# Two transformer layers with split-precision matmuls, attention, feed-forward and pooled mixing

A Trainium2 kernel in raw Bass, and a series of changes to it. Each change is traced through the code, then its result is given.

Each engine has a `Queue` that records closures together with semaphore waits, and `finish` replays the queues inside one `nc.Block()`. A queued instruction returns a token (semaphore, count) unless `quiet` queued it, and `Slots` hands out PSUM banks and SBUF slots with the tokens of their last users. Weights arrive in `RAW` by DMA, are split into high and low F32R halves, and `mm3` forms a product from three matmuls. `attend` is a software pipeline: at step n it scores unit n, transposes unit n - `LAG` into a `PT` slot, and multiplies by the values in two parts one and two steps later, with side work from `fill` in between. The group-norm squares of `kind_a` gather in `SQSA`, which shares its bytes with row 0 of `GR`, so that gain row may be loaded only when the sum has been read.

## The inputs

The reference program's inputs, by name, type and shape:

~~~text
x: float32 [1, 512, 1024]
norm_mix_pre: float32 [1, 1024]
w_in: float32 [1, 1024, 1536]
q_norm_a: float32 [1, 64]
k_norm_a: float32 [1, 64]
sink_b: float32 [1, 8]
group_norm_a: float32 [1, 512]
group_norm_b: float32 [1, 512]
w_out: float32 [1, 1024, 1024]
norm_mix_post: float32 [1, 1024]
norm_ffn_pre: float32 [1, 1024]
w_gate: float32 [1, 1024, 2816]
w_up: float32 [1, 1024, 2816]
w_down: float32 [1, 2816, 1024]
norm_ffn_post: float32 [1, 1024]
norm1_g_2: float32 [1, 1024]
w_in_2: float32 [1, 1024, 2056]
b_forget_2: float32 [1, 8]
w_pool_2: float32 [1, 4, 128, 128]
pool_scale_2: float32 [1, 512]
w_out_2: float32 [1, 1024, 1024]
norm2_g_2: float32 [1, 1024]
w_gate_2: float32 [1, 1024, 2816]
w_up_2: float32 [1, 1024, 2816]
w_down_2: float32 [1, 2816, 1024]
final_g_2: float32 [1024]
~~~

## The kernel

This version passes the check below. Parts that the changes do not touch are left out, as marked.

~~~python
import concourse.bass as bass
from concourse import mybir
from contextlib import ExitStack
F32 = mybir.dt.float32
F32R = mybir.dt.float32r
ALU = mybir.AluOpType
ACT = mybir.ActivationFunctionType
AX = mybir.AxisListType
D, S, NT, KD = 1024, 512, 4, 8
HD = 64
FC = 22
EPS = 1e-6
NEG = -1e30
SBUF0 = 16512
O_XN, O_GR, O_ID, O_IDR, O_SM = 0, 16384, 24576, 25088, 25600
O_RAW, RAW_N, RAW_B = 27648, 3, 4160
O_SPL, SPL_N, SPL_B = O_RAW + RAW_N * RAW_B, 4, 8320
O_H = O_SPL + SPL_N * SPL_B
O_Z = O_H + 32768
Z_B = 212832 - O_Z
C_GMIX, C_GN, C_PS, C_SINK, C_BF, C_SEL, C_M, C_QG, C_KG, C_N = 0, 8, 16, 20, 28, 36, 44, 52, 116, 184
class Sem:
    def __init__(self, name, handle):
        self.name, self.handle, self.n = name, handle, 0
class Queue:
    def __init__(self):
        self.items, self.seen, self.sem = [], {}, None
    def wait(self, *after):
        for t in after:
            if t is None:
                continue
            if isinstance(t, list):
                self.wait(*t)
                continue
            sem, n = t
            if self.seen.get(sem.name, 0) < n:
                self.seen[sem.name] = n
                self.items.append((None, sem.handle, n))
    def __call__(self, fn, *after):
        self.wait(*after)
        self.sem.n += 1
        self.items.append((fn, self.sem.handle, 1))
        return (self.sem, self.sem.n)
    def quiet(self, fn, *after):
        self.wait(*after)
        self.items.append((fn, None, 0))
    def dma(self, out, in_, sem, *after):
        self.wait(*after)
        sem.n += 16
        self.items.append((lambda e: e.dma_start(out, in_), sem.handle, 16))
        return (sem, sem.n)
    def last(self):
        return (self.sem, self.sem.n) if self.sem.n else None
    def run(self, eng):
        for fn, sem, n in self.items:
            if fn is None:
                eng.wait_ge(sem, n)
            elif sem is None:
                fn(eng)
            else:
                fn(eng).then_inc(sem, n)
class Slots:
    def __init__(self, slots):
        self.free = [(s, []) for s in slots]
    def take(self):
        return self.free.pop(0)
    def give(self, slot, *tokens):
        self.free.append((slot, list(tokens)))
def build_kernel(nc, a, out, stop=None, dump=None):
    ctx = ExitStack()
    def at(name, shape, dtype, off):
        return nc.alloc_sbuf_tensor_at(name, shape, dtype, offset=SBUF0 + off)
    def sem(name):
        return Sem(name, ctx.enter_context(nc.semaphore(name)))
    with ctx:
        sp, pe, dve, act, pool = Queue(), Queue(), Queue(), Queue(), Queue()
        queues = dict(pe=pe, dve=dve, act=act, pool=pool)
        def phase(name):
            for k, q in queues.items():
                q.sem = sem(f"{k}_{name}")
        marks = {}
        def now():
            return [q.last() for q in queues.values()]
        XN = at("XN", [128, NT, D], F32, O_XN)
        GR = at("GR", [128, 2, D], F32, O_GR)
        IDF = at("IDF", [128, 128], F32, O_ID)
        IDR = at("IDR", [128, 128], F32R, O_IDR)
        SMC = at("SMC", [128, C_N], F32, O_SM)
        WRK = at("WRK", [128, 512 - C_N], F32, O_SM + 4 * C_N)
        RAW = at("RAW", [128, RAW_N, RAW_B // 4], F32, O_RAW)
        SPL = at("SPL", [128, SPL_N, 2, SPL_B // 8], F32R, O_SPL)
        HT = at("HT", [128, KD, 2, S], F32R, O_H)
        def z(name, shape, dtype, off):
            n = 4
            for s in shape[1:]:
                n *= s
            assert off % 32 == 0 and off + n <= Z_B, (name, off, n, Z_B)
            return at(name, shape, dtype, O_Z + off)
        PS = ctx.enter_context(nc.psum_tensor("PS", [128, 8 * 512], F32))
        def bank(b, n=512, o=0):
            return PS[:, b * 512 + o:b * 512 + o + n]
        banks = Slots(range(8))
        wcol = [0]
        def work(n):
            c = wcol[0]
            wcol[0] += n
            assert wcol[0] <= 512 - C_N, wcol
            return WRK[:, c:c + n]
        def f(x):
            return x.bitcast(F32)
        def mm(out_, lhsT, rhs, start, stop):
            return lambda e: e.matmul(out_, lhsT, rhs, start=start, stop=stop, skip_group_check=True)
        def mm3(out_, l, r, start, stop, after=(), signal=False):
            (lh, ll), (rh, rl) = l, r
            pe.quiet(mm(out_, lh, rh, start, False), *after)
            pe.quiet(mm(out_, lh, rl, False, False))
            last = mm(out_, ll, rh, False, stop)
            return pe(last) if signal else pe.quiet(last)
        def a_copy(o, i, *after, scale=None):
            if scale is None:
                return act(lambda e: e.activation(o, i, ACT.Copy), *after)
            return act(lambda e: e.activation(o, i, ACT.Copy, scale=scale), *after)
        def a_fn(o, i, func, *after, **kw):
            return act(lambda e: e.activation(o, i, func, **kw), *after)
        def tt(q, o, x, y, op, *after):
            return q(lambda e: e.tensor_tensor(o, x, y, op), *after)
        def ts(q, o, x, s1, s2, op0, op1, *after):
            if s2 is None:
                return q(lambda e: e.tensor_scalar(o, x, s1, None, op0), *after)
            return q(lambda e: e.tensor_scalar(o, x, s1, s2, op0, op1), *after)
        def stt(o, x, s, y, op0, op1, *after):
            return dve(lambda e: e.scalar_tensor_tensor(o, x, s, y, op0, op1), *after)
        def copy(q, o, i, *after):
            return q(lambda e: e.tensor_copy(o, i), *after)
        def zero(q, o, *after):
            return q(lambda e: e.memset(o.bitcast(F32), 0.0), *after)
        o_sem = [sem(f"out{i}") for i in range(2 * NT)]
        def finish(loc=None):
            if loc is not None:
                for n, (name, ap) in enumerate(dump.items()):
                    sp.dma(out[name], ap(loc), o_sem[n], now())
            for s in o_sem:
                sp.wait((s, s.n))
            with nc.Block() as block:
                block.sync(sp.run)
                block.tensor(pe.run)
                block.vector(dve.run)
                block.scalar(act.run)
                block.gpsimd(pool.run)
        class Slot:
            def __init__(self, hi, lo, free=None):
                self.hi, self.lo, self.free, self.busy = hi, lo, free, False
        ring = [Slot(SPL[:, n, 0, :], SPL[:, n, 1, :]) for n in range(SPL_N)]
        units, turn_of = [], [0]
        def plan(src, n, slots=None):
            first = len(units)
            for i in range(src.shape[0]):
                if slots is None:
                    slot = ring[turn_of[0] % SPL_N]
                    turn_of[0] += 1
# ... lines 161 to 165 left out
        raw_free = [None] * RAW_N
        loaded, ready, wstate = {}, {}, dict(load=0, split=0)
        def w_load():
            i = wstate["load"]
# ... lines 170 to 173 left out
            r = i % RAW_N
            loaded[i] = sp.dma(RAW[:, r, 0:n], src, raw_sem[r], raw_free[r])
        def w_split():
            i = wstate["split"]
# ... lines 178 to 191 left out
        def w_pieces(n_parts=4):
            u = {}
            def hi_():
                i = wstate["split"]
                assert i < len(units) and not units[i][2].busy and not wstate.get("open")
                wstate["split"], wstate["open"] = i + 1, True
                _, n, slot = units[i]
                slot.busy = True
                raw = RAW[:, i % RAW_N, 0:n]
                u.update(i=i, n=n, slot=slot, raw=raw, t=[a_copy(slot.hi[:, 0:n], raw, loaded[i], slot.free)])
            def lo_(p):
                w = u["n"] // n_parts
                c, slot = slice(p * w, (p + 1) * w), u["slot"]
                u["t"].append(tt(pool, slot.lo[:, c], u["raw"][:, c], f(slot.hi[:, c]), ALU.subtract,
                                 loaded[u["i"]], u["t"][0], slot.free))
                if p == n_parts - 1:
                    raw_free[u["i"] % RAW_N] = ready[u["i"]] = u["t"]
                    wstate["open"] = False
                    w_load()
            return [hi_] + [lambda p=p: lo_(p) for p in range(n_parts)]
        def w_get(i):
            while wstate["split"] <= i:
                assert w_split(), (i, wstate)
            return (units[i][2].hi, units[i][2].lo), ready[i]
        def w_done(i, tok, pump=True):
            units[i][2].busy, units[i][2].free = False, tok
            if pump:
                w_split()
        Z_QB, Z_KA, Z_KB, Z_VA, Z_VB, Z_QA = 0, 16384, 24576, 32768, 43008, 53248
        Z_PT, Z_P, Z_MSK, Z_SQ = 69632, 94208, 102400, 103936
        Z_XD, Z_ED = 8192, 40960
        XO = [z(f"XO{n}", [128, 2, 1024], F32R, o) for n, o in enumerate((Z_QA, Z_QA + 8192, Z_KA, Z_VA))]
        XD = [z(f"XD{n}", [128, 2, 1024], F32R, Z_XD + 8192 * n) for n in range(4)]
# ... lines 225 to 227 left out
        U_IN = plan(a["w1a"], 512)
        plan(a["w1"], 1024)
        U_OUT = plan(a["wo1"][0:4], 1024)
        plan(a["wo1"][4:8], 1024, xo)
        U_GU = plan(a["wgu1"], 1024)
        def plan_down(w):
            first = plan(w[0:14], 1024)
            plan(w[14:18], 1024, xd)
            plan(w[18:22], 1024)
            return first
        U_DN = plan_down(a["wd1"])
        U_FU = plan(a["wfu"], 1040)
        U_V = plan(a["wv"], 1024)
        U_QK = plan(a["wqk"], 1024)
        U_BAND = plan(a["band"], 1024)
        U_WP = plan(a["wpool"], 512)
# ... lines 244 to 246 left out
        def cut(pair, o, n):
            return pair[0][:, o:o + n], pair[1][:, o:o + n]
        def ht(k, o, n):
            return HT[:, k, 0, o:o + n], HT[:, k, 1, o:o + n]
        phase("p1")
        XT = z("XT", [128, KD, S], F32, Z_PT)
# ... lines 253 to 257 left out
        def load_xt(n, ks):
            t = sp.dma(XT[:, ks, :], a["xT"][:, ks, :], xt_sem[n])
            for k in range(ks.start, ks.stop):
                t_xt[k] = t
# ... lines 262 to 269 left out
        QA = z("QA", [128, 8, S], F32R, Z_QA)
        QB = z("QB", [128, 8, S], F32R, Z_QB)
        QBf = z("QBf", [128, 8, S], F32, Z_QB)
        KA = z("KA", [128, 2, 2, S], F32R, Z_KA)
        KB = z("KB", [128, 2, 2, S], F32R, Z_KB)
        VA = z("VA", [128, NT, 2, 320], F32R, Z_VA)
        VB = z("VB", [128, NT, 2, 320], F32R, Z_VB)
        MSK = z("MSK", [128, 384], F32, Z_MSK)
        SQ = z("SQ", [128, S], F32, Z_SQ)
        TABA = z("TABA", [128, 2, NT, HD], F32, 86016)
        TG = z("TG", [128, 4, NT, HD], F32, 88064)
        TMP = [z("TMP0", [128, 3, S], F32, 92160), z("TMP1", [128, 3, S], F32, Z_PT),
               z("TMP2", [128, 3, S], F32, Z_PT + 6144)]
        ST = [z("ST0", [128, 8, 128], F32R, 98304), z("ST1", [128, 8, 128], F32R, Z_PT + 12288)]
        STB = at("STB", [128, 8, 128], F32R, O_H + 6 * 4096)
        TABB = at("TABB", [128, 2, NT, HD], F32, O_GR + 4096)
        TB2 = at("TB2", [128, S], F32, O_GR + 6144)
        JUNK = GR[:, 0, :]
        MH = work(8)
        ONE = work(2)
# ... lines 290 to 292 left out
        def rsqrt(o, x, n, *after):
            return tt(pool, o, x, MH[:, 0:n], ALU.pow, t_mh, *after)
# ... lines 295 to 387 left out
        def tile(i):
            return slice(i * 128, (i + 1) * 128)
# ... lines 390 to 398 left out
        def kv_norm():
# ... lines 400 to 402 left out
            T, KR = TMP[s], TMP[s2][:, 0:2, :].rearrange("p a (i n) -> p (a i) n", n=256)
# ... lines 404 to 451 left out
        def kv_turn(i):
            st, t_s = kv_part[i]
            t, (t_ka[i], t_kb[i]) = turn_halves(ST[st], t_s, [KA[:, :, :, tile(i)].rearrange("p h s t -> p (h s) t"),
                                                              KB[:, :, :, tile(i)].rearrange("p h s t -> p (h s) t")],
                                                (act, act))
            stage.give(st, t)
# ... lines 458 to 484 left out
        def round_heads(R, dst, t_r, t_S):
            th = a_copy(dst[:, :, 0:HD], R, t_r, t_S)
            return [th, tt(dve, dst[:, :, HD:128], R, f(dst[:, :, 0:HD]), ALU.subtract, th, t_S)]
# ... lines 488 to 511 left out
        def q_a_turn(i):
            st, t_s = qa_part[i]
            t, t_qa[i] = turn_halves(ST[st], t_s, [QA[:, 0:4, tile(i)], QA[:, 4:8, tile(i)]], (act, dve))
            stage.give(st, t)
        def q_b_raw():
            for i in range(NT):
                t_qb[i] = a_copy(QBf[:, 0:4, tile(i)], bank(b3[i][0]).rearrange("p (c d) -> p c d", d=128),
                                 t_c3[i], t_rx8, scale=rx8[:, i:i + 1])
                banks.give(b3[i][0], t_qb[i])
# ... lines 521 to 548 left out
        LAG = 3
        def zero_blocks(places, keys, *after):
            out_ = []
            for h in (0, 1):
                ks = [set(keys(2 * h)), set(keys(2 * h + 1))]
                js = sorted(ks[0] | ks[1])
                for q in (0, 1):
                    for j in js:
                        if j not in ks[q]:
                            out_ += [zero(pool, x[:, :, j - js[0], q * 128:(q + 1) * 128], *after) for x in places[h]]
            return out_
        def attend(unit, P, fill):
            n_units = len(unit)
            st = [dict() for _ in unit]
            ot = {}
            def span(kind, h):
                ks = [j for i in (2 * h, 2 * h + 1) for j in kind["keys"](i)]
                return min(ks), max(ks) + 1
            def step_scores(u):
                kind, p, h, e, i = unit[u]
                mask, sink = kind.get("mask"), kind.get("sink")
                d = st[u]
                n = 128 * len(kind["keys"](i))
                b, free = banks.take()
                t_s = kind["scores"](p, e, i, bank(b, n), free)
                (cols, cfree), (ps, pfree) = ring5.take(), p_slots.take()
                nm, den, rd = (cols[:, c:c + 1] for c in range(3))
                pt = P[:, ps, 0:n]
                if sink is not None:
                    t_sk = copy(pool, P[:, ps, n:n + 1], sink(2 * p + e), pfree, t_nsink)
                if mask is None:
                    t_m = dve(lambda e_: e_.tensor_reduce(nm, bank(b, n), AX.X, ALU.max, negate=True), t_s, cfree)
                    src = bank(b, n)
                else:
                    m, t_mask = mask(i)
                    init = 3e38 if sink is None else nsink[:, 2 * p + e:2 * p + e + 1]
                    t_m = dve(lambda e_: e_.tensor_tensor_reduce(pt, bank(b, n), m, -1.0, init, ALU.add, ALU.min, nm),
                              t_s, cfree, pfree, t_mask, t_nsink)
                    banks.give(b, t_m)
                    src = pt
                if sink is not None:
                    src, t_m = P[:, ps, 0:n + 1], [t_m, t_sk]
                d.update(cols=cols, ps=ps, pt=pt, n=n, src=src, t_m=t_m, nm=nm, den=den, rd=rd, pfree=pfree, b=b)
            def step_exp(u):
                kind, p, h, e, i = unit[u]
                d = st[u]
                nm, den, src = d["nm"], d["den"], d["src"]
                if kind.get("mask") is None:
                    d["e"] = a_fn(d["pt"], src, ACT.Exp, d["t_m"], d["pfree"], bias=nm, accum_out=den)
                    banks.give(d["b"], d["e"])
                else:
                    d["e"] = a_fn(src, src, ACT.Exp, d["t_m"], bias=nm, scale=-1.0, accum_out=den)
# ... lines 601 to 606 left out
            def step_turn(u):
                kind, p, h, e, i = unit[u]
                d = st[u]
                ks = kind["keys"](i)
                j0, j1 = span(kind, h)
                if i % 2 == 0:
                    d["pt_slot"] = kind["pt"][h].take()
                else:
                    d["pt_slot"] = st[u - 1]["pt_slot"]
                PT, free = d["pt_slot"]
                b, bfree = banks.take()
                for c in range(len(ks)):
                    fn = (lambda c: lambda e_: e_.transpose(bank(b, 128, c * 128), d["pt"][:, c * 128:(c + 1) * 128],
                                                            IDF[:, :]))(c)
                    if c == len(ks) - 1:
                        t = pe(fn, d["p"], bfree, t_idf)
                    else:
                        pe.quiet(fn, d["p"], bfree, t_idf)
                p_slots.give(d["ps"], t)
                q = (i % 2) * 128
                dst = lambda hl: PT[:, hl, ks[0] - j0:ks[-1] + 1 - j0, q:q + 128]
                blocks = bank(b, d["n"]).rearrange("p (c d) -> p c d", d=128)
                th = a_copy(dst(0), blocks, t, free)
                tl = tt(dve, dst(1), blocks, f(dst(0)), ALU.subtract, th, free)
                banks.give(b, tl)
                d["t"] = [th, tl]
            def step_pv(u, part):
                kind, p, h, e, i = unit[u]
                j0, j1 = span(kind, h)
                PT = st[u]["pt_slot"][0]
                js = list(range(j0, j1))
                cut_ = (len(js) + 1) // 2
                mine = js[:cut_] if part == 0 else js[cut_:]
                if h == 0 and e == 0 and part == 0:
                    ot[0] = banks.take()
                ob, free = ot[0]
                for j in mine:
                    first = h == 0 and e == 0 and j == j0
                    last = j == j1 - 1
                    t = mm3(bank(ob, 256, h * 256), kind["values"](p, e, j),
                            (PT[:, 0, j - j0, :], PT[:, 1, j - j0, :]), first, last and h == 1 and e == 1,
                            after=[free, st[u]["t"], st[u - 1]["t"], kind["t_v"]], signal=last)
                if part == 1:
                    kind["pt"][h].give(PT, t, st[u]["pt_slot"][1])
                    if h == 1 and e == 1:
                        banks.give(ob, *kind["done"](p, bank(ob), t))
            for n in range(n_units + LAG + 3):
                if n < n_units:
                    step_scores(n)
                if 0 <= n - 1 < n_units:
                    step_norm(n - 1)
                for fn in fill.get(n, ()):
                    fn()
                if 0 <= n - LAG < n_units:
                    step_turn(n - LAG)
                if n < n_units:
                    step_exp(n)
                for lag, part in ((LAG + 1, 0), (LAG + 2, 1)):
                    u = n - lag
                    if 0 <= u < n_units and unit[u][4] % 2 == 1:
                        step_pv(u, part)
        def pairs(kind):
            return [(kind, p, h, e, i) for p in range(4) for h in (0, 1) for e in (0, 1) for i in (2 * h, 2 * h + 1)]
        def mt(k):
            return HT[:, k, 0, :], HT[:, k, 1, :]
        t_mt = [None] * 8
        SQSA = at("SQSA", [128, S], F32, O_GR)
        SQSB = z("SQSB", [128, S], F32, Z_VA + 8192)
        def group_norm_chunk(k0, sqs, sq_state, t_free):
            def done(p, ob, t):
                k = k0 + p
                g = SMC[:, C_GN + k:C_GN + k + 1]
                hi, lo = mt(k)
                th = a_copy(hi, ob, t, t_free, scale=g)
                t_sq = a_fn(sqs if p == 0 else SQ[:, :], ob, ACT.Square, t, sq_state["free"], sq_state.get("sq"))
                tl = stt(lo, ob, g, f(hi), ALU.mult, ALU.subtract, th, t_sq, t_free)
                if p == 0:
                    sq_state["t"] = t_sq
                else:
                    sq_state["t"] = sq_state["sq"] = tt(pool, sqs, sqs, SQ[:, :], ALU.add, t_sq, sq_state["t"])
                t_mt[k] = [th, tl]
                return t_sq, tl
            return done
        def group_rstd(r, sqs, sq_state):
            b, free = banks.take()
            for i in range(NT):
                t = pe(mm(bank(b, 1, i), sqs[:, tile(i)], ONE[:, 0:1], i == 0, i == NT - 1), sq_state["t"], free, t_one)
            t = ts(dve, r, bank(b, 4), 1.0 / 512, EPS, ALU.mult, ALU.add, t)
            banks.give(b, t)
            return rsqrt(r, r, 4, t)
        def qk_scores(Q, K, keys, t_q, t_k):
            def scores(p, e, i, o, free):
                ks = keys(i)
                kk = slice(ks[0] * 128, ks[-1] * 128 + 128)
                q = Q[:, 2 * p + e, tile(i)]
                pe.quiet(mm(o, q, K[:, p // 2, 0, kk], True, False), free, t_q[i], [t_k[j] for j in ks])
                return pe(mm(o, q, K[:, p // 2, 1, kk], False, True))
            return scores
        t_tb2, rope_t = [None], {}
        def rope_piece(i, n):
            v = lambda x: x.rearrange("p c (h d) -> p c h d", d=HD)
            tb = TB2[:, :].rearrange("p (c d) -> p c d", c=4)
            if n < 4:
                c = slice(2 * (n % 2), 2 * (n % 2) + 2)
                src, dst = QBf[:, c, tile(i)], QBf[:, 4 + c.start:4 + c.stop, tile(i)]
            if n < 2:
                co = TABB[:, 0, i, :].unsqueeze(1).unsqueeze(1).to_broadcast([128, 2, 2, HD])
                rope_t[i, n] = tt(pool, v(dst), v(src), co, ALU.mult, t_qb[i], t_tabb)
            elif n < 4:
                c2 = slice(0, 4)
                x, y = ((0, 32), (32, 0))[n - 2]
                si = TABB[:, 1, i, x:x + 32].unsqueeze(1).unsqueeze(1).to_broadcast([128, 4, 2, 32])
                rope_t[i, n] = tt(pool, v(tb)[:, :, :, x:x + 32], v(QBf[:, c2, tile(i)])[:, :, :, y:y + 32], si,
                                  ALU.mult, t_qb[i], t_tb2[0], t_tabb)
            else:
                c = slice(2 * (n - 4), 2 * (n - 4) + 2)
                dst = QBf[:, 4 + c.start:4 + c.stop, tile(i)]
                rope_t[i, n] = tt(pool, dst, dst, tb[:, c, :], ALU.add, [rope_t[i, m] for m in range(4)])
                if n == 5:
                    t_tb2[0] = [rope_t[i, 4], rope_t[i, 5]]
        stb = [None]
        def q_b_round(i):
            R = QBf[:, 4:8, tile(i)].rearrange("p c (h d) -> p c h d", d=HD)
            dst = lambda o: STB[:, :, o:o + HD].rearrange("p (c h) d -> p c h d", h=2)
            th = a_copy(dst(0), R, t_tb2[0], stb[0], t_ht_free)
            stb[0] = [th, tt(dve, dst(HD), R, f(dst(0)), ALU.subtract, th)]
        def q_b_turn(i):
            t, t_qb[i] = turn_halves(STB, stb[0], [QB[:, 0:4, tile(i)], QB[:, 4:8, tile(i)]], (act, act))
            stb[0] = [stb[0], t]
        PTA = [z(f"PTA{n}", [128, 2, NT, 256], F32R, Z_PT + 8192 * n) for n in range(3)]
        PTB = [z(f"PTB{n}", [128, 2, 3, 256], F32R, Z_PT + 6144 * n) for n in range(4)]
        P = z("P", [128, 4, S], F32, Z_P)
        q_a_turn(3)
        pt_a = Slots(PTA)
        for sl in pt_a.free + p_slots.free:
            sl[1].append(now())
        t_msk = sp.dma(MSK[:, :], a["mask"][:, 0:384], c_sem[4])
        t_ht_free = []
        sqa, sqb = dict(free=[]), dict(free=[])
        def start_b():
            parts3[7]()
            w_split()
            q_b_raw()
            t_ht_free.append(pe.last())
            sqa["free"].append(now())
        va = lambda V: (lambda p, e, j: tuple(V[:, j, hl, 64 + 128 * (p // 2) - 64 * e:192 + 128 * (p // 2) - 64 * e]
                                              for hl in (0, 1)))
        keys_a = lambda i: range(NT)
        keys_b = lambda i: range(max(0, i - 1), min(NT - 1, i + 1) + 1)
        pt_b = [Slots(PTB[2:4]), Slots(PTB[0:2])]
        def zeros(kind_pt, keys, h):
            places = [[], []]
            places[h] = [x for x, _ in kind_pt[h].free]
            t = [now(), zero_blocks(places, keys, now())]
            for _, after in kind_pt[h].free:
                after.append(t)
        kind_a = dict(pt=[pt_a, pt_a], keys=keys_a, scores=qk_scores(QA, KA, keys_a, t_qa, t_ka), values=va(VA), t_v=t_va,
                      done=group_norm_chunk(0, SQSA[:, :], sqa, t_ht_free))
        kind_b = dict(pt=pt_b, keys=keys_b, scores=qk_scores(QB, KB, keys_b, t_qb, t_kb), values=va(VB), t_v=t_vb,
                      mask=lambda i: (MSK[:, 128:384] if i == 0 else MSK[:, 0:256] if i == 3 else MSK[:, 0:384], t_msk),
                      sink=lambda h: nsink[:, h:h + 1],
                      done=group_norm_chunk(4, SQSB[:, :], sqb, t_ht_free))
        ra, rb = work(4), work(4)
        t_r = {}
        def stats_a():
            t_r["a"] = group_rstd(ra, SQSA[:, :], sqa)
            for n in range(2):
                t_gr[n] = sp.dma(GR[:, n, :], a["gain"][n].to_broadcast([128, D]), g_sem[n], now())
            sqb["free"].append(pe.last())
            sqb["sq"] = sqa["sq"]
            for slot in xo:
                slot.busy, slot.free = False, pe.last()
        bo = [[None, None] for _ in range(NT)]
        t_o = {}
        def out_part(i, part, ks):
            bo[i][part] = [banks.take() for _ in range(2)]
            for c in range(2):
                for n, (u, k) in enumerate(ks):
                    t_o[i, part, c] = out_unit(i, part, c, u, k, n == 0, n == len(ks) - 1, n == len(ks) - 1)
        def out_unit(i, part, c, u, k, first, last, signal):
            pair, t_w = w_get(u)
            m = mt(k)
            b, free = bo[i][part][c]
            return mm3(bank(b), (m[0][:, tile(i)], m[1][:, tile(i)]), cut(pair, c * 512, 512), first, last,
                       after=[free if first else None, t_w, t_mt[k]], signal=signal)
        def out_3(part, ks):
            i = NT - 1
            if bo[i][part] is None:
                bo[i][part] = [banks.take() for _ in range(2)]
            for u, k in ks:
                for c in range(2):
                    t = t_o[i, part, c] = out_unit(i, part, c, u, k, k % 4 == 0, k % 4 == 3, True)
                w_done(u, t, pump=False)
        half_a = [(U_OUT + k, k) for k in range(4)]
        half_b = [(U_OUT + k, k) for k in range(4, 8)]
        t_gr = [None, None]
        fill = {}
        def put(n, fn):
            fill.setdefault(n, []).append(fn)
        put(0, parts3[6])
        put(1, start_b)
        for i in range(NT):
            for n in range(6):
                put(2 + 7 * i + n, lambda i=i, n=n: rope_piece(i, n))
            put(9 + 7 * i, lambda i=i: q_b_round(i))
            put(11 + 7 * i, lambda i=i: q_b_turn(i))
        put(32 + LAG + 3, stats_a)
        at_step = 34 + LAG + 3
        for n in range(4):
            for fn in w_pieces():
                put(at_step, fn)
                at_step += 1
        put(64 + LAG + 1, lambda: out_part(0, 0, half_a))
        put(32 + LAG, lambda: zeros(pt_b, keys_b, 0))
        put(32 + LAG + 2, lambda: zeros(pt_b, keys_b, 1))
        attend(pairs(kind_a) + pairs(kind_b), P, fill)
        t_attn = now()
        if stop == "attnB":
            return finish(locals())
        HALF = (slice(0, 512), slice(512, 1024))
        ecols = Slots([work(3) for _ in range(6)])
        def row_rstd(srcs, junk, *after):
            cols, cf = ecols.take()
            sq = [a_fn(junk[:, HALF[c]], src, ACT.Square, t, cf, *after, scale=1.0 / 32, accum_out=cols[:, c:c + 1])
                  for c, (src, t) in enumerate(srcs)]
            t = ts(dve, cols[:, 0:1], cols[:, 0:1], cols[:, 1:2], EPS, ALU.add, ALU.add, *sq)
            return cols, sq, rsqrt(cols[:, 2:3], cols[:, 0:1], 1, t)
        def add_normed(i, srcs, gain, t_gain, E, gap, *after):
            cols, sq, t_r_ = row_rstd(srcs, E[:, 1, :], *after)
            gap()
            read, t_xi = [], []
            for c, (src, t) in enumerate(srcs):
                read.append(stt(E[:, 0, HALF[c]], src, cols[:, 2:3], gain[:, HALF[c]], ALU.mult, ALU.mult,
                                t_r_, sq, t, t_gain, *after))
                t_xi.append(tt(pool if c and i < NT - 1 else dve, XN[:, i, HALF[c]], XN[:, i, HALF[c]], E[:, 0, HALF[c]], ALU.add,
                               read[-1]))
            ecols.give(cols, read)
            return read, t_xi
        def normed(i, t_xi, gain, t_gain, E, gap, *after):
            cols, sq, t_r_ = row_rstd([(XN[:, i, HALF[c]], t_xi[c]) for c in range(2)], E[:, 1, :], *after)
            gap()
            t = [stt(E[:, 1, h], XN[:, i, h], cols[:, 2:3], gain[:, h], ALU.mult, ALU.mult, t_r_, sq, t_gain, *after)
                 for h in HALF]
            ecols.give(cols, t)
            return t
        t_h = [None] * NT
        hbuf = {}
        def turn_h(E, slots):
            def turn_(i):
                s, t_n = hbuf.pop(i)
                toks = []
                for half in range(2):
                    t, t2 = turn(lambda c, half=half: E[:, s, 1, half * 512 + c * 128:half * 512 + (c + 1) * 128],
                                 t_n[half], 4, lambda hl: HT[:, 4 * half:4 * half + 4, hl, tile(i)])
                    toks.append(t2)
                slots.give(s, t)
                t_h[i] = toks
            return turn_
        def no_gap():
            pass
        def both(gaps):
            def run():
                gaps[0]()
                gaps[1]()
            return run
        def tail(m, m3, chain, turn_):
            m(0)
            chain(0, [no_gap, no_gap])
            m(1)
            chain(1, [no_gap, no_gap])
            m(2)
            turn_(0)
            m3[0]()
            def gap():
                turn_(1)
                w_split()
            chain(2, [gap, w_split])
            m3[1]()
            w_split()
            w_split()
            m3[2]()
            m3[3]()
            chain(3, [lambda: turn_(2), no_gap])
        def ffn(u0, G, SG, GP, t_low, t_high, turn_):
            sg, gp = Slots([0, 1]), Slots([0, 1])
            t_g = []
            def products(u, b, free, c0, n, first, last, done, mid=None):
                pair, t_w = w_get(u)
                for k in range(KD):
# ... lines 896 to 928 left out
        def down(u0, G, t_g):
            bs = [[banks.take() for _ in range(2)] for _ in range(NT)]
            toks = {}
            def products(i, c, u, k, first, last, signal):
                pair, t_w = w_get(u)
                b, free = bs[i][c]
                return mm3(bank(b), (G[:, k, 0, tile(i)], G[:, k, 1, tile(i)]), cut(pair, c * 512, 512), first, last,
                           after=[free if first else None, t_w, t_g[k]], signal=signal)
# ... lines 937 to 948 left out
            def m(i):
                for c in range(2):
                    for k in range(14, FC):
                        toks[i, c] = products(i, c, u0 + k, k, False, k == FC - 1, k == FC - 1)
            def m3(ks):
                for k in ks:
                    for c in range(2):
                        t = toks[3, c] = products(3, c, u0 + k, k, False, k == 17, True)
                    w_done(u0 + k, t, pump=False)
            return bs, toks, m, [lambda ks=ks: m3(ks) for ks in ((18, 19), (20, 21), (14, 15), (16, 17))]
        phase("o1")
        E = z("E", [128, 2, 2, D], F32, Z_PT)
        e_slots = Slots([0, 1])
        def chain_o1(i, gaps):
            s, free = e_slots.take()
            after = [free, t_attn]
            srcs = []
            for c, h in enumerate(HALF):
                b = bo[i][0][c][0]
                t = a_copy(E[:, s, 0, h], bank(b), t_o[i, 0, c], t_r["a"], after, scale=ra[:, i:i + 1])
                banks.give(b, t)
                b = bo[i][1][c][0]
                t = stt(E[:, s, 0, h], bank(b), rb[:, i:i + 1], E[:, s, 0, h], ALU.mult, ALU.add, t, t_o[i, 1, c],
                        t_r["b"])
                banks.give(b, t)
                srcs.append((E[:, s, 0, h], t))
            _, t_xi = add_normed(i, srcs, GR[:, 0, :], t_gr[0], E[:, s, :, :], gaps[0], after)
            hbuf[i] = (s, normed(i, t_xi, GR[:, 1, :], t_gr[1], E[:, s, :, :], gaps[1]))
        def m_o1(i):
            if i > 0:
                out_part(i, 0, half_a)
            out_part(i, 1, half_b)
            if i == 0:
                t_r["b"] = group_rstd(rb, SQSB[:, :], sqb)
        turn_o = turn_h(E, e_slots)
        tail(m_o1, [lambda p=p, h=h: out_3(p, (half_a, half_b)[p][2 * h:2 * h + 2]) for p in (0, 1) for h in (0, 1)],
             chain_o1, turn_o)
        if stop == "out1":
            turn_o(3)
            return finish(locals())
        phase("f1")
        G = z("G", [128, FC, 2, S], F32R, 8192)
        SG = z("SG", [128, 2, S], F32, 0)
        GP = z("GP", [128, 2, S], F32, 4096)
        t_epi = now()
        t_g = ffn(U_GU, G, SG, GP, [t_attn, t_epi], t_epi, turn_o)
        for n in range(2):
            t_gr[n] = sp.dma(GR[:, n, :], a["gain"][2 + n].to_broadcast([128, D]), g_sem[n], t_epi)
        if stop == "gu1":
            return finish(locals())
        phase("d1")
        bs, t_dn, m_d, m_d3 = down(U_DN, G, t_g)
        t_dead = now()
        E = z("E2", [128, 2, 2, D], F32, Z_ED)
        e_slots = Slots([0, 1])
# ... lines 1004 to 1012 left out
        if stop == "d1":
            turn_d(3)
            return finish(locals())
        phase("p2")
        t_down = now()
        Z_Q2, Z_K2, Z_V2, Z_X, Z_Y, Z_YH, Z_MK2, Z_R = 0, 16384, 32768, 57344, 59392, 61440, 65536, 67584
        Q2 = z("Q2", [128, 4, 2, S], F32R, Z_Q2)
# ... lines 1020 to 1023 left out
        YH = z("YH", [128, 2, S], F32R, Z_YH)
        MSK2 = z("MSK2", [128, S], F32, Z_MK2)
        U = z("U", [128, 2, NT, S], F32R, Z_R + 16384)
        Z_L = Z_R + 32768
        LT = z("LT", [128, 4, 32], F32, Z_L)
        ZF = z("ZF", [128, 6, 32], F32, Z_L + 512)
        TRI = z("TRI", [128, S], F32, Z_L + 1280)
        CR = z("CR", [128, S], F32, Z_L + 3328)
# ... lines 1032 to 1092 left out
        TL = z("TL", [128, 2, S], F32, 0)
        CH = z("CH", [128, S], F32R, Z_L + 3328)
# ... lines 1095 to 1125 left out
        P = z("P2", [128, 4, S], F32, Z_R)
        PTC = [[z(f"PTC{n}", [128, 2, 2, 256], F32R, Z_R + 8192 + 4096 * n) for n in range(2)],
# ... lines 1128 to 1151 left out
        def pool_mix(g):
# ... lines 1153 to 1159 left out
            banks.give(b, tl)
            t_mt[4 + g] = [th, tl]
            t_pl[g] = t
            if g == 3:
                w_done(U_WP, t, pump=False)
        def out_pool(g):
            i, c = g // 2, g % 2
            b, free = banks.take()
            for k in range(4):
                pair, t_w = w_get(U_OUT2 + k)
                m = mt(4 + k)
                t = mm3(bank(b), (m[0][:, tile(i)], m[1][:, tile(i)]), cut(pair, c * 512, 512), k == 0, k == 3,
                        after=[free, t_w, t_mt[4 + k]], signal=k == 3 or g == 7)
                if g == 7:
                    w_done(U_OUT2 + k, t, pump=False)
            t_xp[i][c] = tt(dve, XN[:, i, HALF[c]], XN[:, i, HALF[c]], bank(b), ALU.add, t)
            banks.give(b, t_xp[i][c])
        t_yh = [None, None]
        def pick(h, *after):
            o, y = YH[rows, h % 2, :], f(Y2[rows, :])
            t_yh[h % 2] = ts(pool, o, y, SMC[rows, C_SEL + h:C_SEL + h + 1], 1.0, ALU.mult, ALU.mult, t_xy, t_x0,
                             *after)
        keys_c = lambda i: range(i + 1)
        def scores_c(p, e, i, o, free):
            n = 128 * (i + 1)
            r = slice(64 * e, 64 * e + 64)
            mm3(o, (Q2[r, p, 0, tile(i)], Q2[r, p, 1, tile(i)]), (K2[r, p, 0, 0:n], K2[r, p, 1, 0:n]), True, False,
                after=[free, t_q2[p], t_k2[p]])
            t = pe(mm(o, X2[:, tile(i)], YH[:, e, 0:n], False, True), t_yh[e])
            if i == NT - 1 and p < 3:
                pick(2 * p + 2 + e, t)
            return t
        def pair_c(p, ob, t):
            hi, lo = mt(p)
            th = a_copy(hi, ob, t, t_pl)
            tl = tt(dve, lo, ob, f(hi), ALU.subtract, th, t_pl)
            t_mt[p] = [th, tl]
            return [tl]
        pick(0)
        pick(1)
        for n in range(2):
            t_gr[n] = sp.dma(GR[:, n, :], a["gain"][4 + n].to_broadcast([128, D]), g_sem[n], t_down)
        zeros(pt_c, keys_c, 0)
        kind_c = dict(pt=pt_c, keys=keys_c, scores=scores_c, mask=lambda i: (MSK2[:, S - 128 * (i + 1):], t_c[1]),
                      values=lambda p, e, j: tuple(V2[:, j, hl, p, 64 * e:64 * e + 128] for hl in (0, 1)),
                      t_v=[t_v2, t_x0], done=pair_c)
        fill = {}
        put(0, lambda: band(0))
        put(1, lambda: band(1))
        put(1, lambda: band(2))
        put(2, lambda: band(3))
        for g in range(4):
            put(3 + g, lambda g=g: pool_mix(g))
        for g in range(8):
            put(8 + 2 * g, lambda g=g: out_pool(g))
        for at_step in (4, 5, 6):
            put(at_step, w_split)
        at_step = 23
        for n in range(4):
            put(at_step, w_split)
            at_step += 3
        put(4, lambda: zeros(pt_c, keys_c, 1))
        attend(pairs(kind_c), P, fill)
        t_attn = now()
        if stop == "attn2":
            return finish(locals())
        phase("o2")
        E = z("E3", [128, 2, 2, D], F32, Z_R)
# ... lines 1228 to 1241 left out
        def add_plain(i, t, bs_i):
            outs = []
            for c, h in enumerate(HALF):
                outs.append(tt(dve, XN[:, i, h], XN[:, i, h], bank(bs_i[c][0]), ALU.add, t[i, c], t_xp[i][c]))
                banks.give(bs_i[c][0], outs[-1])
            return outs
        def chain_o2(i, gaps):
            s, free = e_slots.take()
            t_xi = add_plain(i, t_o2, bs[i])
            hbuf[i] = (s, normed(i, t_xi, GR[:, 0, :], t_gr[0], E[:, s, :, :], both(gaps), free, t_attn))
# ... lines 1252 to 1262 left out
        E = z("E4", [128, 2, 2, D], F32, Z_ED)
# ... lines 1264 to 1276 left out
    def kmajor(w, per):
        k, n = w.shape
        return w.reshape(k // (128 * per), per, 128, n).transpose(0, 2, 1, 3).reshape(-1, 128, per * n)
    def colmajor(w):
        return w.reshape(8, 128, -1, 128).transpose(2, 1, 0, 3).reshape(-1, 128, 1024)
    def gate_up(g, u):
        return c(np.stack([colmajor(g), colmajor(u)], axis=1).reshape(-1, 128, 1024))
# ... lines 1284 to 1338 left out
    def table(ang):
        ang = ang.astype(np.float32).astype(np.float64)
        co, si = np.cos(ang), np.sin(ang)
        both = np.stack([np.concatenate([co, co], axis=1), np.concatenate([-si, si], axis=1)])
        return c(both.reshape(2, 4, 128, 64).transpose(2, 0, 1, 3).astype(np.float32))
# ... lines 1344 to 1351 left out
def kernel(**inputs):
# ... lines 1353 to 1357 left out
    aps = {name[3:]: nc.dram_tensor(name, v.shape, _mybir.dt.from_np(v.dtype), kind="ExternalInput").ap()
           for name, v in arrays.items()}
    out = nc.dram_tensor("out_0", (1, S, D), F32, kind="ExternalOutput").ap()
# ... lines 1361 to 1364 left out
~~~

## The check

Each version is built for the chip and then run in the instruction-level simulator with its race detector on. The run must end, and the outputs must be finite and agree with the reference within bounds. A version can fail by a data race (a PSUM bank conflict among them), a semaphore race, a deadlock, NaN or inf, wrong values, a read of memory that it has not written, or a refusal by the build. The simulator fills memory that was never written with NaN and refuses most reads of bytes that still belong to an earlier tile.

## Change 1, to the kernel above

~~~diff
--- before.py
+++ after.py
@@ -650,7 +650,7 @@
                     kind["pt"][h].give(PT, t, st[u]["pt_slot"][1])
                     if h == 1 and e == 1:
                         banks.give(ob, *kind["done"](p, bank(ob), t))
-            for n in range(n_units + LAG + 3):
+            for n in range(n_units + LAG + 4):
                 if n < n_units:
                     step_scores(n)
                 if 0 <= n - 1 < n_units:
@@ -661,10 +661,11 @@
                     step_turn(n - LAG)
                 if n < n_units:
                     step_exp(n)
-                for lag, part in ((LAG + 1, 0), (LAG + 2, 1)):
-                    u = n - lag
-                    if 0 <= u < n_units and unit[u][4] % 2 == 1:
-                        step_pv(u, part)
+                for lag, part in ((1, 0), (2, 1)):
+                    for d in (1, 0):
+                        u = n - LAG - lag - d
+                        if 0 <= u < n_units and unit[u][4] % 2 == 1 and unit[u][0]["late"] == d:
+                            step_pv(u, part)
         def pairs(kind):
             return [(kind, p, h, e, i) for p in range(4) for h in (0, 1) for e in (0, 1) for i in (2 * h, 2 * h + 1)]
         def mt(k):
@@ -760,9 +761,9 @@
             t = [now(), zero_blocks(places, keys, now())]
             for _, after in kind_pt[h].free:
                 after.append(t)
-        kind_a = dict(pt=[pt_a, pt_a], keys=keys_a, scores=qk_scores(QA, KA, keys_a, t_qa, t_ka), values=va(VA), t_v=t_va,
+        kind_a = dict(late=0, pt=[pt_a, pt_a], keys=keys_a, scores=qk_scores(QA, KA, keys_a, t_qa, t_ka), values=va(VA), t_v=t_va,
                       done=group_norm_chunk(0, SQSA[:, :], sqa, t_ht_free))
-        kind_b = dict(pt=pt_b, keys=keys_b, scores=qk_scores(QB, KB, keys_b, t_qb, t_kb), values=va(VB), t_v=t_vb,
+        kind_b = dict(late=1, pt=pt_b, keys=keys_b, scores=qk_scores(QB, KB, keys_b, t_qb, t_kb), values=va(VB), t_v=t_vb,
                       mask=lambda i: (MSK[:, 128:384] if i == 0 else MSK[:, 0:256] if i == 3 else MSK[:, 0:384], t_msk),
                       sink=lambda h: nsink[:, h:h + 1],
                       done=group_norm_chunk(4, SQSB[:, :], sqb, t_ht_free))
@@ -817,8 +818,8 @@
                 put(at_step, fn)
                 at_step += 1
         put(64 + LAG + 1, lambda: out_part(0, 0, half_a))
-        put(32 + LAG, lambda: zeros(pt_b, keys_b, 0))
-        put(32 + LAG + 2, lambda: zeros(pt_b, keys_b, 1))
+        put(32 + LAG + 1, lambda: zeros(pt_b, keys_b, 0))
+        put(32 + LAG + 3, lambda: zeros(pt_b, keys_b, 1))
         attend(pairs(kind_a) + pairs(kind_b), P, fill)
         t_attn = now()
         if stop == "attnB":
@@ -1200,7 +1201,7 @@
         for n in range(2):
             t_gr[n] = sp.dma(GR[:, n, :], a["gain"][4 + n].to_broadcast([128, D]), g_sem[n], t_down)
         zeros(pt_c, keys_c, 0)
-        kind_c = dict(pt=pt_c, keys=keys_c, scores=scores_c, mask=lambda i: (MSK2[:, S - 128 * (i + 1):], t_c[1]),
+        kind_c = dict(late=1, pt=pt_c, keys=keys_c, scores=scores_c, mask=lambda i: (MSK2[:, S - 128 * (i + 1):], t_c[1]),
                       values=lambda p, e, j: tuple(V2[:, j, hl, p, 64 * e:64 * e + 128] for hl in (0, 1)),
                       t_v=[t_v2, t_x0], done=pair_c)
         fill = {}
~~~

The change runs `step_pv` one step later for `kind_b` and `kind_c`, lengthens the loop of `attend` by a step, and queues both `zeros` calls for `pt_b` one step later. Two things are to be checked: whether `ot[0]` is handed back before the next pair takes it, and whether each `PTB` slot is still in the free list of `pt_b` when `zeros` runs.

For a late kind, unit 33 takes `ot[0]` in part 0 at step 33 + 3 + 1 + 1 = 38. The last unit of `kind_a`, 31, gives its bank back in part 1 at step 36. Inside `kind_b`, unit 39 gives at step 45 and unit 41 takes at 46. Each bank is back before the next take.

`step_turn(n - LAG)` is not delayed: at step 35 unit 32, with i = 0, runs `kind["pt"][h].take()` and removes `PTB[2]`. The call for h = 0 now stands at 32 + `LAG` + 1 = 36 and walks `kind_pt[h].free`, which holds only `PTB[3]`.

By `keys_b`, tile 0 has keys 0 and 1, tile 1 has 0 to 2, so the turns leave block 2, columns 0:128, of `PTB[2]` to `zero_blocks`. Nothing writes it. At step 39 part 1 of unit 33 reads `PT[:, 0, j - j0, :]` with j = 2, all 256 columns. The block starts at `Z_PT` + 12288 + 2048 = `Z_PT` + 14336, inside `PTA[1]`, so the read meets the earlier tile's bytes.

Verdict: it reads memory that it has not written, or goes out of bounds.

Result: the version read memory that it had not written, or went out of bounds.

~~~text
RuntimeError: Attempt to read data for sbuf tensor PTB2_93 (id: 50) accessed memory that's potentially conflicting with
  - PTA1_89 (line 72, 
~~~

## Change 2, to the kernel above

~~~diff
--- before.py
+++ after.py
@@ -560,7 +560,7 @@
         def attend(unit, P, fill):
             n_units = len(unit)
             st = [dict() for _ in unit]
-            ot = {}
+            ot, later = {}, []
             def span(kind, h):
                 ks = [j for i in (2 * h, 2 * h + 1) for j in kind["keys"](i)]
                 return min(ks), max(ks) + 1
@@ -649,8 +649,8 @@
                 if part == 1:
                     kind["pt"][h].give(PT, t, st[u]["pt_slot"][1])
                     if h == 1 and e == 1:
-                        banks.give(ob, *kind["done"](p, bank(ob), t))
-            for n in range(n_units + LAG + 3):
+                        later.extend(kind["done"](p, ob, t))
+            for n in range(n_units + LAG + 4):
                 if n < n_units:
                     step_scores(n)
                 if 0 <= n - 1 < n_units:
@@ -661,10 +661,14 @@
                     step_turn(n - LAG)
                 if n < n_units:
                     step_exp(n)
-                for lag, part in ((LAG + 1, 0), (LAG + 2, 1)):
-                    u = n - lag
-                    if 0 <= u < n_units and unit[u][4] % 2 == 1:
+                if later:
+                    later.pop(0)()
+                for lag, late, part in ((3, True, 1), (2, True, 0), (2, False, 1), (1, False, 0)):
+                    u = n - LAG - lag
+                    if 0 <= u < n_units and unit[u][4] % 2 == 1 and unit[u][0]["late"](u) == late:
                         step_pv(u, part)
+            for fn in later:
+                fn()
         def pairs(kind):
             return [(kind, p, h, e, i) for p in range(4) for h in (0, 1) for e in (0, 1) for i in (2 * h, 2 * h + 1)]
         def mt(k):
@@ -677,15 +681,22 @@
                 k = k0 + p
                 g = SMC[:, C_GN + k:C_GN + k + 1]
                 hi, lo = mt(k)
-                th = a_copy(hi, ob, t, t_free, scale=g)
-                t_sq = a_fn(sqs if p == 0 else SQ[:, :], ob, ACT.Square, t, sq_state["free"], sq_state.get("sq"))
-                tl = stt(lo, ob, g, f(hi), ALU.mult, ALU.subtract, th, t_sq, t_free)
-                if p == 0:
-                    sq_state["t"] = t_sq
-                else:
-                    sq_state["t"] = sq_state["sq"] = tt(pool, sqs, sqs, SQ[:, :], ALU.add, t_sq, sq_state["t"])
-                t_mt[k] = [th, tl]
-                return t_sq, tl
+                d = {}
+                def copy_():
+                    d["h"] = a_copy(hi, bank(ob), t, t_free, scale=g)
+                def low():
+                    d["l"] = stt(lo, bank(ob), g, f(hi), ALU.mult, ALU.subtract, d["h"], t_free)
+                    t_mt[k] = [d["h"], d["l"]]
+                def square():
+                    d["sq"] = a_fn(sqs if p == 0 else SQ[:, :], bank(ob), ACT.Square, t, d["l"], sq_state["free"],
+                                   sq_state.get("sq"))
+                    banks.give(ob, d["sq"])
+                def add():
+                    if p == 0:
+                        sq_state["t"] = d["sq"]
+                    else:
+                        sq_state["t"] = sq_state["sq"] = tt(pool, sqs, sqs, SQ[:, :], ALU.add, d["sq"], sq_state["t"])
+                return [copy_, low, square, add]
             return done
         def group_rstd(r, sqs, sq_state):
             b, free = banks.take()
@@ -760,9 +771,9 @@
             t = [now(), zero_blocks(places, keys, now())]
             for _, after in kind_pt[h].free:
                 after.append(t)
-        kind_a = dict(pt=[pt_a, pt_a], keys=keys_a, scores=qk_scores(QA, KA, keys_a, t_qa, t_ka), values=va(VA), t_v=t_va,
+        kind_a = dict(late=lambda u: u < 28, pt=[pt_a, pt_a], keys=keys_a, scores=qk_scores(QA, KA, keys_a, t_qa, t_ka), values=va(VA), t_v=t_va,
                       done=group_norm_chunk(0, SQSA[:, :], sqa, t_ht_free))
-        kind_b = dict(pt=pt_b, keys=keys_b, scores=qk_scores(QB, KB, keys_b, t_qb, t_kb), values=va(VB), t_v=t_vb,
+        kind_b = dict(late=lambda u: True, pt=pt_b, keys=keys_b, scores=qk_scores(QB, KB, keys_b, t_qb, t_kb), values=va(VB), t_v=t_vb,
                       mask=lambda i: (MSK[:, 128:384] if i == 0 else MSK[:, 0:256] if i == 3 else MSK[:, 0:384], t_msk),
                       sink=lambda h: nsink[:, h:h + 1],
                       done=group_norm_chunk(4, SQSB[:, :], sqb, t_ht_free))
@@ -810,7 +821,7 @@
                 put(2 + 7 * i + n, lambda i=i, n=n: rope_piece(i, n))
             put(9 + 7 * i, lambda i=i: q_b_round(i))
             put(11 + 7 * i, lambda i=i: q_b_turn(i))
-        put(32 + LAG + 3, stats_a)
+        put(32 + LAG + 4, stats_a)
         at_step = 34 + LAG + 3
         for n in range(4):
             for fn in w_pieces():
@@ -1191,16 +1202,18 @@
             return t
         def pair_c(p, ob, t):
             hi, lo = mt(p)
-            th = a_copy(hi, ob, t, t_pl)
-            tl = tt(dve, lo, ob, f(hi), ALU.subtract, th, t_pl)
-            t_mt[p] = [th, tl]
-            return [tl]
+            def split():
+                th = a_copy(hi, bank(ob), t, t_pl)
+                tl = tt(dve, lo, bank(ob), f(hi), ALU.subtract, th, t_pl)
+                t_mt[p] = [th, tl]
+                banks.give(ob, tl)
+            return [split]
         pick(0)
         pick(1)
         for n in range(2):
             t_gr[n] = sp.dma(GR[:, n, :], a["gain"][4 + n].to_broadcast([128, D]), g_sem[n], t_down)
         zeros(pt_c, keys_c, 0)
-        kind_c = dict(pt=pt_c, keys=keys_c, scores=scores_c, mask=lambda i: (MSK2[:, S - 128 * (i + 1):], t_c[1]),
+        kind_c = dict(late=lambda u: True, pt=pt_c, keys=keys_c, scores=scores_c, mask=lambda i: (MSK2[:, S - 128 * (i + 1):], t_c[1]),
                       values=lambda p, e, j: tuple(V2[:, j, hl, p, 64 * e:64 * e + 128] for hl in (0, 1)),
                       t_v=[t_v2, t_x0], done=pair_c)
         fill = {}
~~~

The change delays most `step_pv` calls by a step, splits the group-norm work into four callbacks popped from `later` one per step, and moves `stats_a` one step later. Two things are to be checked: whether the three `PTA` slots suffice while `step_pv` holds each longer, and whether the last `add` into `SQSA` is queued before `stats_a` reads `sqa`.

An even unit u takes a `PTA` slot in `step_turn` at step u + 3. Its partner u + 1, below 28, gives it back in part 1 at (u + 1) + 3 + 3 = u + 7. In that step the turn runs first and takes the third slot, for u + 4; the next take, at u + 9, follows the give. Units 28 to 31 give a step sooner, so three slots suffice.

Unit 31 is not late, so its part 1 extends `later` at step 36, after that step's pop. `copy_`, `low`, `square` and `add` of p = 3 pop at steps 37, 38, 39 and 40. `stats_a` is a fill of step 39, so it sums three chunks only.

It also queues the DMA into `GR[:, 0, :]` behind `now()`, whose pool token is the `rsqrt` just queued. `SQSA` is 2048 bytes at `O_GR`, inside that 4096-byte row. The add of step 40 writes `SQSA` on a later pool count, which the DMA never waits for, and the add waits on no `g_sem`. The two writes are unordered.

Verdict: it fails with a data race.

Result: the version failed with a data race.

~~~text
RaceCondition: Single-core race (core 0)
WRITE(GR_50) without proper synchronization with prior op WRITE(SQSA_86) which is Pool instruction #106, but this WRITE is only synchronized with Pool instructions through #103. The current op is SDMA packets on HWDGE queue of SP (qSPDynamicHW) engines 0,1,2,3,4,5,6,7,8,9,10,11,12,13,14,15 (#32 on engine 0).
Prior Instruction I-11090 :  PL TensorTensor wait:S[act_p1]>=162 out=[dt.float32@SQSA_86_set:[[512, 128], [1, 512]]] in=[dt.float32@SQSA_86_set:[[512, 128], [1, 512]], dt.float32@SQ_75_set:[[512, 128], [1, 512]]] op=AluOpType.add  update:S[pool_p1]++1
[cut]
~~~

## Change 3, to the kernel above

~~~diff
--- before.py
+++ after.py
@@ -560,7 +560,7 @@
         def attend(unit, P, fill):
             n_units = len(unit)
             st = [dict() for _ in unit]
-            ot = {}
+            ot, later = {}, []
             def span(kind, h):
                 ks = [j for i in (2 * h, 2 * h + 1) for j in kind["keys"](i)]
                 return min(ks), max(ks) + 1
@@ -649,8 +649,8 @@
                 if part == 1:
                     kind["pt"][h].give(PT, t, st[u]["pt_slot"][1])
                     if h == 1 and e == 1:
-                        banks.give(ob, *kind["done"](p, bank(ob), t))
-            for n in range(n_units + LAG + 3):
+                        later.extend(kind["done"](p, ob, t))
+            for n in range(n_units + LAG + 4):
                 if n < n_units:
                     step_scores(n)
                 if 0 <= n - 1 < n_units:
@@ -661,10 +661,14 @@
                     step_turn(n - LAG)
                 if n < n_units:
                     step_exp(n)
-                for lag, part in ((LAG + 1, 0), (LAG + 2, 1)):
-                    u = n - lag
-                    if 0 <= u < n_units and unit[u][4] % 2 == 1:
+                if later:
+                    later.pop(0)()
+                for lag, late, part in ((3, True, 1), (2, True, 0), (2, False, 1), (1, False, 0)):
+                    u = n - LAG - lag
+                    if 0 <= u < n_units and unit[u][4] % 2 == 1 and unit[u][0]["late"](u) == late:
                         step_pv(u, part)
+            for fn in later:
+                fn()
         def pairs(kind):
             return [(kind, p, h, e, i) for p in range(4) for h in (0, 1) for e in (0, 1) for i in (2 * h, 2 * h + 1)]
         def mt(k):
@@ -677,15 +681,22 @@
                 k = k0 + p
                 g = SMC[:, C_GN + k:C_GN + k + 1]
                 hi, lo = mt(k)
-                th = a_copy(hi, ob, t, t_free, scale=g)
-                t_sq = a_fn(sqs if p == 0 else SQ[:, :], ob, ACT.Square, t, sq_state["free"], sq_state.get("sq"))
-                tl = stt(lo, ob, g, f(hi), ALU.mult, ALU.subtract, th, t_sq, t_free)
-                if p == 0:
-                    sq_state["t"] = t_sq
-                else:
-                    sq_state["t"] = sq_state["sq"] = tt(pool, sqs, sqs, SQ[:, :], ALU.add, t_sq, sq_state["t"])
-                t_mt[k] = [th, tl]
-                return t_sq, tl
+                d = {}
+                def copy_():
+                    d["h"] = a_copy(hi, bank(ob), t, t_free, scale=g)
+                def low():
+                    d["l"] = stt(lo, bank(ob), g, f(hi), ALU.mult, ALU.subtract, d["h"], t_free)
+                    t_mt[k] = [d["h"], d["l"]]
+                def square():
+                    d["sq"] = a_fn(sqs if p == 0 else SQ[:, :], bank(ob), ACT.Square, t, d["l"], sq_state["free"],
+                                   sq_state.get("sq"))
+                    banks.give(ob, d["sq"])
+                def add():
+                    if p == 0:
+                        sq_state["t"] = d["sq"]
+                    else:
+                        sq_state["t"] = sq_state["sq"] = tt(pool, sqs, sqs, SQ[:, :], ALU.add, d["sq"], sq_state["t"])
+                return [copy_, low, square, add]
             return done
         def group_rstd(r, sqs, sq_state):
             b, free = banks.take()
@@ -760,9 +771,9 @@
             t = [now(), zero_blocks(places, keys, now())]
             for _, after in kind_pt[h].free:
                 after.append(t)
-        kind_a = dict(pt=[pt_a, pt_a], keys=keys_a, scores=qk_scores(QA, KA, keys_a, t_qa, t_ka), values=va(VA), t_v=t_va,
+        kind_a = dict(late=lambda u: u < 28, pt=[pt_a, pt_a], keys=keys_a, scores=qk_scores(QA, KA, keys_a, t_qa, t_ka), values=va(VA), t_v=t_va,
                       done=group_norm_chunk(0, SQSA[:, :], sqa, t_ht_free))
-        kind_b = dict(pt=pt_b, keys=keys_b, scores=qk_scores(QB, KB, keys_b, t_qb, t_kb), values=va(VB), t_v=t_vb,
+        kind_b = dict(late=lambda u: True, pt=pt_b, keys=keys_b, scores=qk_scores(QB, KB, keys_b, t_qb, t_kb), values=va(VB), t_v=t_vb,
                       mask=lambda i: (MSK[:, 128:384] if i == 0 else MSK[:, 0:256] if i == 3 else MSK[:, 0:384], t_msk),
                       sink=lambda h: nsink[:, h:h + 1],
                       done=group_norm_chunk(4, SQSB[:, :], sqb, t_ht_free))
@@ -1191,16 +1202,18 @@
             return t
         def pair_c(p, ob, t):
             hi, lo = mt(p)
-            th = a_copy(hi, ob, t, t_pl)
-            tl = tt(dve, lo, ob, f(hi), ALU.subtract, th, t_pl)
-            t_mt[p] = [th, tl]
-            return [tl]
+            def split():
+                th = a_copy(hi, bank(ob), t, t_pl)
+                tl = tt(dve, lo, bank(ob), f(hi), ALU.subtract, th, t_pl)
+                t_mt[p] = [th, tl]
+                banks.give(ob, tl)
+            return [split]
         pick(0)
         pick(1)
         for n in range(2):
             t_gr[n] = sp.dma(GR[:, n, :], a["gain"][4 + n].to_broadcast([128, D]), g_sem[n], t_down)
         zeros(pt_c, keys_c, 0)
-        kind_c = dict(pt=pt_c, keys=keys_c, scores=scores_c, mask=lambda i: (MSK2[:, S - 128 * (i + 1):], t_c[1]),
+        kind_c = dict(late=lambda u: True, pt=pt_c, keys=keys_c, scores=scores_c, mask=lambda i: (MSK2[:, S - 128 * (i + 1):], t_c[1]),
                       values=lambda p, e, j: tuple(V2[:, j, hl, p, 64 * e:64 * e + 128] for hl in (0, 1)),
                       t_v=[t_v2, t_x0], done=pair_c)
         fill = {}
~~~

The change delays most `step_pv` calls by a step and splits the group-norm work into four callbacks popped from `later` one per step, with `stats_a` kept at its step. Two things are to be checked: whether `sqa["t"]` and `sqa["sq"]` name the last `add` into `SQSA` when `stats_a` runs, and whether giving back `ob` on `d["sq"]` alone covers the read in `low`.

Unit 31 is not below 28, so its part 1 runs at step 31 + 3 + 2 = 36, after that step's pop. `copy_`, `low`, `square` and `add` of p = 3 pop at steps 37, 38, 39 and 40. `put(32 + LAG + 3, stats_a)` is step 38, and fills precede the pop. `sqa["t"]` and `sqa["sq"]` therefore name the add of p = 2, popped at step 33.

`stats_a` sums three chunks and queues the gain DMA into `GR[:, 0, :]` behind the `now()` of step 38. `SQSA` is 2048 bytes at `O_GR`, inside that 4096-byte row. The add of step 40, `tt(pool, sqs, sqs, SQ[:, :], ALU.add, d["sq"], sq_state["t"])`, waits on an `act` and a `pool` token, never on `g_sem[0]`. It can read `SQSA` after the gain row has landed there.

`square` waits on `d["l"]`, and `low` waits on `d["h"]`, so `d["sq"]` follows all three reads of `ob` and covers the bank. The DMA's write and the add's read remain unordered.

Verdict: it fails with a data race.

Result: the version failed with a data race.

~~~text
RaceCondition: Single-core race (core 0)
READ(SQSA_86) without proper synchronization with prior op WRITE(GR_50) that updates g0 to 16, but this READ only waited on g0 >= 0. The prior op is SDMA packets on HWDGE queue of SP (qSPDynamicHW) engines 0,1,2,3,4,5,6,7,8,9,10,11,12,13,14,15 (#32 on engine 0).
Prior Instruction I-191 :  SP DMACopy wait:S[pool_p1]>=96 out=[dt.float32@GR_50_set:[[2048, 128], [1, 1024]]] in=[dt.float32@in_gain_set:[[0, 128], [1, 1024]]] queue=qSPDynamicHW mode=Copy oob_is_err=True cce_op=AluOpType.bypass single_packet=False ant_dge_precooked=True  update:S[g0]+=16
Current Instruction I-11090 :  PL TensorTensor wait:S[act_p1]>=162 out=[dt.float32@SQSA_86_set:[[512, 128], [1, 512]]] in=[dt.float32@SQSA_86_set:[[512, 128], [1, 512]], dt.float32@SQ_75_set:[[512, 128], [1, 512]]] op=AluOpType.add  update:S[pool_p1]++1
~~~
